# A change to a kernel

A Trainium2 kernel in raw Bass. Each change is traced through the code before it is run; then its result is given, and at the end why.

## The inputs

From the reference program:

~~~python
D_MODEL = 1024
BATCH = 1
SEQ = 2048
DEPTH = 1
CHUNK = 64
D_MIX = D_MODEL
EPS = 1e-5
NEG = -1e30
F_FLOOR = 1e-6
A_DK = 128
A_DV = 128
A_WIDTH = D_MIX // 2
A_HEADS = A_WIDTH // A_DV
A_CHUNK = 16
POOL_WINDOWS = (2, 4, 8, 16)
B_GROUPS = 4
B_WIDTH = D_MIX // 4
B_GDIM = B_WIDTH // B_GROUPS
C_WIDTH = D_MIX - A_WIDTH - B_WIDTH
C_HEAD_DIM = 64
C_Q_HEADS = C_WIDTH // C_HEAD_DIM
C_KV_HEADS = 2
C_KV_WIDTH = C_KV_HEADS * C_HEAD_DIM
WINDOW = 128
N_PREV_CHUNKS = WINDOW // CHUNK - 1
D_IN = 3 * A_WIDTH + B_WIDTH + C_WIDTH + 2 * C_KV_WIDTH + D_MIX
ALPHA = (2.0 * DEPTH) ** 0.25
BETA = (8.0 * DEPTH) ** -0.25
kernel_name = 'hybrid_hgrn2_pool_swa_sink_deepnorm'
_drawn_inputs = setup_inputs
def setup_inputs(seed: int = 0) -> dict:
    key = jax.random.key(seed)
    ks = jax.random.split(key, 12)
    f32 = jnp.float32
    x = jax.random.normal(ks[0], (BATCH, SEQ, D_MODEL), f32)
    w_in = jax.random.normal(ks[1], (DEPTH, D_MODEL, D_IN), f32) * D_MODEL ** -0.5
    b_in = 0.02 * jax.random.normal(ks[2], (DEPTH, D_IN), f32)
    lb_logits = 0.5 * jax.random.normal(ks[3], (DEPTH, A_WIDTH), f32)
    a_norm_gain = 1.0 + 0.05 * jax.random.normal(ks[4], (DEPTH, A_WIDTH), f32)
    pool_w = jax.random.normal(ks[5], (DEPTH, B_GROUPS, B_GDIM, B_GDIM), f32) * B_GDIM ** -0.5
    pool_scale = 1.0 + 0.05 * jax.random.normal(ks[6], (DEPTH, B_WIDTH), f32)
    attn_sinks = 0.5 * jax.random.normal(ks[7], (DEPTH, C_Q_HEADS), f32)
    w_out = jax.random.normal(ks[8], (DEPTH, D_MIX, D_MODEL), f32) * (D_MIX ** -0.5) * BETA
    b_out = 0.02 * jax.random.normal(ks[9], (DEPTH, D_MODEL), f32)
    ln_gain = 1.0 + 0.05 * jax.random.normal(ks[10], (DEPTH, D_MODEL), f32)
    ln_bias = 0.02 * jax.random.normal(ks[11], (DEPTH, D_MODEL), f32)
    return {'x': x, 'w_in': w_in, 'b_in': b_in, 'lb_logits': lb_logits,
            'a_norm_gain': a_norm_gain, 'pool_w': pool_w, 'pool_scale': pool_scale,
            'attn_sinks': attn_sinks, 'w_out': w_out, 'b_out': b_out,
            'ln_gain': ln_gain, 'ln_bias': ln_bias}
def setup_inputs(seed=0):
    import zlib
    import numpy as np
    out = dict(_drawn_inputs(seed))
    spreads = {}
    factors = {'b_in': 6.34,
     'a_norm_gain': 5.684,
     'pool_scale': 8.0,
     'attn_sinks': 8.0,
     'b_out': 3.5,
     'ln_bias': 2.835}
    for name, (base, spread) in spreads.items():
        noise = np.random.default_rng([zlib.crc32(name.encode()), seed]).standard_normal(out[name].shape)
        drawn = base * np.exp(spread * noise) if base else spread * noise
        out[name] = __import__('jax').numpy.asarray(drawn.astype(out[name].dtype))
    for name, factor in factors.items():
        out[name] = (out[name] * factor).astype(out[name].dtype)
    return out
~~~

## The kernel

This version passes the check below. Parts that the changes do not touch are left out, as marked.

~~~python
from contextlib import ExitStack
import numpy as np
import concourse.bass as bass
from concourse import mybir
F32 = mybir.dt.float32
F32R = mybir.dt.float32r
I32 = mybir.dt.int32
ALU = mybir.AluOpType
ACT = mybir.ActivationFunctionType
AX = mybir.AxisListType
P = 128
D = 1024
SEQ = 2048
TB = 512
BLOCKS = SEQ // TB
KT = D // P
A_HEADS, B_TILES, KV = 4, 2, 2
HD = 64
EPS = 1e-5
F_FLOOR = 1e-6
NEG = -1e30
ALPHA = 2.0 ** 0.25
SCALE = HD ** -0.5
EXP_CAP = 2.0 ** 60
POOL_WINDOWS = (2, 4, 8, 16)
PAD = 16
CHUNK = 128
CHUNKS = TB // CHUNK
PAIRS = TB // P
LEVELS = (8, 16, 32, 64)
IN_UNITS = 26
OUT_UNITS = 8
UNITS = IN_UNITS + OUT_UNITS
XP = KT // 2
ROWS = TB // P
U_CQ, U_CK, U_CV, U_B = 0, 2, 3, 4
U_HEAD = (6, 10, 14, 18)
U_LOGITS = 3
U_GATE = (9, 13, 17, 21, 22, 23, 24, 25)
CHAINS = tuple(sorted(U_GATE + U_HEAD + tuple(u + 1 for u in U_HEAD)))
M_C, M_B, M_A = 0, 2, 4
PR_BIN, PR_LB, PR_GAIN, PR_PSC, PR_SINK = 0, 26, 30, 34, 36
PR_N = 40
K_ID, K_MEAN, K_R16, K_R128, K_PEN, K_CORR, K_WINV, K_MASK = 0, 128, 256, 768, 1280, 1408, 1440, 1442
K_N = K_MASK + 128 + 4 * 64
def column_order():
# ... lines 47 to 50 left out
    k0, v0, z0 = c0 + c, c0 + c + kv, c0 + c + 2 * kv
    def heads(base, g):
        return np.concatenate([base + (j * 2 + g) * HD + np.arange(HD) for j in range(KV)])
    tiles = [heads(c0, 0), heads(c0, 1), k0 + np.arange(P), v0 + np.arange(P)]
# ... lines 55 to 61 left out
def mixing_order():
    tiles = [2 * 256 + 256 + np.concatenate([(j * 2 + g) * HD + np.arange(HD) for j in range(KV)]) for g in range(2)]
    tiles += [512 + t * P + np.arange(P) for t in range(B_TILES)]
    return tiles + [h * P + np.arange(P) for h in range(A_HEADS)]
def constants():
    k = np.zeros((P, K_N), np.float32)
    t = np.arange(TB)
    k[:, K_ID:K_ID + P] = np.eye(P)
    k[:, K_MEAN:K_MEAN + P] = 1.0 / P
    k[:, K_R16:K_R16 + TB] = t % 16 != 0
    k[:, K_R128:K_R128 + TB] = t % CHUNK != 0
    k[0:HD, K_PEN:K_PEN + HD] = NEG
    for g, w in enumerate(POOL_WINDOWS):
        rows = slice((g % 2) * HD, (g % 2) * HD + HD)
        k[rows, K_CORR + (g // 2) * PAD:K_CORR + (g // 2 + 1) * PAD] = w / np.minimum(np.arange(PAD) + 1, w)
        k[rows, K_WINV + g // 2] = 1.0 / w
    s, tt = np.arange(P)[:, None], np.arange(P)[None, :]
    k[:, K_MASK:K_MASK + P] = (s // 8 == tt // 8) & (s <= tt)
    for n, lv in enumerate(LEVELS):
        upper = (tt // lv % 2 == 1)[0]
        m = (s // (2 * lv) == tt // (2 * lv)) & (s // lv % 2 == 0)
        k[:, K_MASK + P + 64 * n:K_MASK + P + 64 * (n + 1)] = m[:, upper]
    return k
def schedule():
    table = [([], []) for _ in range(UNITS)]
    MID, AFTER = 0, 1
    def put(n, half, *step):
        table[n][half].append(step)
# ... lines 90 to 118 left out
    return table
def unit_bank(n):
    return n if n < 4 else n % 2
def w_slot(u):
    u %= UNITS
    return 1 if u == UNITS - 1 else u % 3
HEAD_PIECES = [("w", 0), ("w", 1), ("w", 2)]
SPLITS = [[("w", n + 3)] for n in range(IN_UNITS)]
SPLITS += [[("x", XP + j), ("w", IN_UNITS + 3 + j)] for j in range(XP)]
SPLITS += [[], [("w", 33)], [("w", 34)], [("w", 35), ("w", 36)]]
BODY_PIECES = [p for after in SPLITS for p in after]
AHEAD_LOADS = 2
PER = {
    "unit_done": UNITS, "w_hi": UNITS, "w_lo": UNITS, "x_hi": XP, "x_lo": XP,
    "proj_taken": IN_UNITS, "e_ready": 16, "d_ready": 16, "sig_ready": 16, "sig_used": 8,
    "floored": A_HEADS, "logf_ready": A_HEADS, "diff_ready": 6 * A_HEADS, "exp_ready": 6 * A_HEADS,
    "prep_done": A_HEADS, "turned": 16, "scores_done": 16, "turn_taken": 16, "scores_taken": 16,
# ... lines 136 to 144 left out
AHEAD = ("y_taken", "out_landed")
def trunk_kernel(nc, xt, xr, w, params, consts, pool_w, b_out, ln_gain, ln_bias, out):
    S_TABLE = schedule()
    with ExitStack() as ctx:
        def sb(name, shape, dt=F32):
            return ctx.enter_context(nc.sbuf_tensor(name, shape, dt))
        def bank(n):
            return ctx.enter_context(nc.psum_tensor(f"bank{n}", [P, 512], F32))
        sem = {name: ctx.enter_context(nc.semaphore(name)) for name in PER}
        raw_in = [ctx.enter_context(nc.semaphore(f"raw_in{i}")) for i in range(2)]
        first_x_in = [ctx.enter_context(nc.semaphore(f"first_x_in{j}")) for j in range(XP)]
        params_in = ctx.enter_context(nc.semaphore("params_in"))
        consts_in = ctx.enter_context(nc.semaphore("consts_in"))
        rest_in = ctx.enter_context(nc.semaphore("rest_in"))
        dve_ready = ctx.enter_context(nc.semaphore("dve_setup"))
        act_ready = ctx.enter_context(nc.semaphore("act_setup"))
        dve_step = ctx.enter_context(nc.semaphore("dve_step"))
        act_step = ctx.enter_context(nc.semaphore("act_step"))
        banks = [bank(n) for n in range(8)]
# ... lines 164 to 173 left out
        kc = sb("kc", [P, K_N])
# ... lines 175 to 193 left out
        heads = [sb(f"heads{i}", [P, 10, TB]) for i in range(2)]
        N_Q8, N_K8, N_L, N_QIN, N_KEND, N_EIN, N_V = 0, 1, 2, 6, 7, 8, 9
        state = sb("state", [P, A_HEADS, P])
        kv_nat = [sb(f"kv_nat{i}", [P, 2 * P]) for i in range(2)]
        sct = [sb(f"sct{i}", [P, P]) for i in range(2)]
        osq = [sb(f"osq{i}", [P, TB]) for i in range(2)]
        kt_ = sb("kt_", [P, HD + TB])
        vt_ = sb("vt_", [P, HD + TB])
        qt = [heads[1][:, i, :] for i in range(2)]
        v_win = [heads[1][:, 2 + i, :] for i in range(2)]
        prob = [heads[1][:, 4 + i, :] for i in range(2)]
        pt = heads[1][:, 6, :]
        cmax = sb("cmax", [P, 2, 4])
        nm = sb("nm", [P, 2, 4])
        es = sb("es", [P, 2, 4])
# ... lines 209 to 219 left out
        def nth(b, name, n):
            return b * PER[name] + (n + (PER[name] if name in AHEAD else 0))
        def nth_before(b, name, n):
            return b * PER[name] + n
        def used_event(n):
            if n in U_GATE:
                return "mix_ready", U_GATE.index(n) + 1
            return "sig_used", 1 + [u for u in CHAINS if u not in U_GATE].index(n)
        block = ctx.enter_context(nc.Block())
        @block.sync
        def _(sp):
            pieces = HEAD_PIECES + BODY_PIECES + BODY_PIECES[:AHEAD_LOADS]
            def load(b, i):
                kind, n = pieces[i]
                if i >= 2:
                    k2, n2 = pieces[i - 2]
                    if b is None:
                        sp.wait_ge(sem[f"{k2}_lo"], n2 + 1)
                    else:
                        if i - 2 >= len(HEAD_PIECES) + len(BODY_PIECES):
                            n2 += PER[f"{k2}_lo"]
                        sp.wait_ge(sem[f"{k2}_lo"], nth(b, f"{k2}_lo", n2 + 1))
                src = w[n % UNITS] if kind == "w" else xt[b + 1, n - XP]
                sp.dma_start(raw[i % 2][:], src).then_inc(raw_in[i % 2], 16)
            load(None, 0)
            for j in range(XP):
                sp.dma_start(mixed[:, 2 * j:2 * j + 2, :], xt[0, j].rearrange("p (a t) -> p a t", a=2)).then_inc(first_x_in[j], 16)
            load(None, 1)
            sp.dma_start(par[:], params).then_inc(params_in, 16)
            load(None, 2)
            sp.dma_start(kc[:], consts).then_inc(consts_in, 16)
            for i in range(len(HEAD_PIECES), len(HEAD_PIECES) + AHEAD_LOADS):
                load(None, i)
            with sp.Fori(0, BLOCKS) as b:
                for i in range(len(HEAD_PIECES) + AHEAD_LOADS, len(pieces)):
                    load(b, i)
                    if pieces[i] == ("w", 26):
                        sp.wait_ge(sem["chunk_done"], nth(b, "chunk_done", 12))
                        sp.wait_ge(sem["out_landed"], nth_before(b, "out_landed", 16 * ROWS))
                    if pieces[i] in (("w", 26), ("w", 27)):
                        for s in range(2 * pieces[i][1] - 52, 2 * pieces[i][1] - 50):
                            sp.dma_start(rows[:, s, :], xr[b, s]).then_inc(sem["x_in"], 16)
                for i in range(2):
                    sp.wait_ge(sem["pool_row"], nth(b, "pool_row", i + 1))
                    sp.dma_start(out[b, i], rows[:, i, :]).then_inc(sem["out_landed"], 16)
                    sp.wait_ge(sem["dve_row"], nth(b, "dve_row", i + 1))
                    sp.dma_start(out[b, 2 + i], rows[:, 2 + i, :]).then_inc(sem["out_landed"], 16)
            sp.wait_ge(sem["out_landed"], PER["out_landed"] * (BLOCKS + 1))
            total = len(HEAD_PIECES) + AHEAD_LOADS + BLOCKS * len(BODY_PIECES)
            for i in range(2):
                sp.wait_ge(raw_in[i], 16 * ((total + 1 - i) // 2))
        @block.gpsimd
        def _(pool):
            pool.sem_inc(sem["out_landed"], PER["out_landed"])
            pool.wait_ge(rest_in, 16 * 7)
            with pool.Fori(0, BLOCKS) as b:
                for s in range(2):
                    pool.wait_ge(sem["scaled"], nth(b, "scaled", s + 1))
                    nc.gpsimd.tensor_tensor(rows[:, s, :], rows[:, s, :], beta[:], ALU.add).then_inc(sem["pool_row"], 1)
        @block.tensor
        def _(pe):
# ... lines 281 to 285 left out
                    pe.wait_ge(sem["y_taken"], nth_before(b, "y_taken", n + 1))
# ... lines 287 to 295 left out
                        pe.wait_ge(sem["y_taken"], nth_before(b, "y_taken", 2 * ROWS))
# ... lines 297 to 304 left out
                mm.then_inc(sem["unit_done"], 1)
            def project_out(b, n, mid):
# ... lines 307 to 315 left out
                for j in range(2):
                    if j == 1:
                        mid()
                    for s in range(ROWS):
                        if n == IN_UNITS and j == 0:
                            if s < 2:
                                pe.wait_ge(sem["proj_taken"], nth(b, "proj_taken", IN_UNITS - 1 + s))
                            elif s == 2:
                                pe.wait_ge(sem["scores_taken"], nth(b, "scores_taken", 16))
                            else:
                                pe.wait_ge(sem["turn_taken"], nth(b, "turn_taken", 16))
                        for step, (mx, wx) in enumerate(((mix_hi, w_hi), (mix_hi, w_lo), (mix_lo, w_hi))):
                            mm = nc.tensor.matmul(banks[4 * half + s][:], mx[:, 2 * kp + j, s * P:s * P + P],
                                                  wx[ws][:, j * 512:j * 512 + 512],
                                                  start=(kp == 0 and j == 0 and step == 0),
                                                  stop=(kp == 3 and j == 1 and step == 2))
                mm.then_inc(sem["unit_done"], 1)
            def v_turn(b, e):
                if e == 0:
                    pe.wait_ge(sem["proj_taken"], nth(b, "proj_taken", U_CV + 1))
                for p in range(PAIRS):
                    mm = nc.tensor.transpose(banks[2 + e][:, p * P:p * P + P], vt_[:, p * P + e * HD:p * P + e * HD + P], ident)
                mm.then_inc(sem["v_turned"], 1)
            def logits(b, p):
                for j in range(KV):
                    r = slice(j * HD, j * HD + HD)
                    for e in range(2):
                        at = p * P + e * HD
                        for g in range(2):
                            mm = nc.tensor.matmul(banks[6 + j][e * HD:e * HD + HD, g * P:g * P + P],
                                                  qt[g][r, at:at + HD], kt_[r, at:at + P], start=True, stop=True)
                mm.then_inc(sem["logits_done"], 1)
            def p_turn(b, p):
                pe.wait_ge(sem["p_ready"], nth(b, "p_ready", p + 1))
                if p:
                    pe.wait_ge(sem["pt_taken"], nth(b, "pt_taken", p))
                for h in range(4):
                    mm = nc.tensor.transpose(banks[4][:, h * P:h * P + P], prob[p % 2][:, h * P:h * P + P], ident)
                mm.then_inc(sem["p_turned"], 1)
            def attend(b, p):
                pe.wait_ge(sem["pt_taken"], nth(b, "pt_taken", p + 1))
                if p == 0:
                    pe.wait_ge(sem["v_taken"], nth(b, "v_taken", 2))
                else:
                    pe.wait_ge(sem["attend_taken"], nth(b, "attend_taken", p))
                pv = pt.rearrange("k (j g e t) -> k j g e t", j=2, g=2, e=2)
                ov = banks[5][:, 0:2 * P].rearrange("d (g e t) -> d g e t", g=2, e=2)
                for j in range(KV):
                    r = slice(j * HD, j * HD + HD)
                    for e in range(2):
                        mm = nc.tensor.matmul(ov[r, :, e, :], v_win[e][:, p * P + j * HD:p * P + j * HD + HD],
                                              pv[:, j, :, e, :], start=True, stop=True)
                mm.then_inc(sem["attend_done"], 1)
            def pool_mix(b, t):
                pe.wait_ge(rest_in, 16 * 7)
                pe.wait_ge(sem["pooled"], nth(b, "pooled", t + 1))
                pe.wait_ge(sem["v_taken"], nth(b, "v_taken", t + 1))
                nc.tensor.matmul(banks[2 + t][:], pw[:, t, :], pooled[t][:], start=True, stop=True).then_inc(sem["pool_done"], 1)
            def chunk_scores(b, h, c):
                i = h * CHUNKS + c
# ... lines 376 to 384 left out
                nc.tensor.transpose(banks[3][:, 0:P], hb[:, N_KEND, t], ident)
                nc.tensor.transpose(banks[3][:, P:2 * P], hb[:, N_V, t], ident).then_inc(sem["turned"], 1)
                if i:
                    pe.wait_ge(sem["scores_taken"], nth(b, "scores_taken", i))
                nc.tensor.matmul(banks[2][:, 0:P], hb[:, N_K8, t], hb[:, N_Q8, t], start=True, stop=True)
                for n, lv in enumerate(LEVELS):
                    upper = hb[:, N_L + n, t].rearrange("d (g two t) -> d g two t", two=2, t=lv)[:, :, 1, :]
                    mm = nc.tensor.matmul(banks[2][:, P + 64 * n:P + 64 * n + 64], hb[:, N_L + n, t], upper, start=True, stop=True)
                mm.then_inc(sem["scores_done"], 1)
            def chunk_out(b, h, c):
                i = h * CHUNKS + c
# ... lines 396 to 406 left out
                nc.tensor.matmul(banks[4][:, 0:P], vn, sct[i % 2][:], start=True, stop=False)
                nc.tensor.matmul(banks[4][:, 0:P], state[:, h, :], hb[:, N_QIN, t], start=False, stop=True).then_inc(sem["chunk_done"], 1)
            def norm(b, h):
                pe.wait_ge(sem["o_taken"], nth(b, "o_taken", h * CHUNKS + CHUNKS))
                if h:
                    pe.wait_ge(sem["mean_taken"], nth(b, "mean_taken", h))
                nc.tensor.matmul(banks[6][:], mean_w, osq[h % 2][:], start=True, stop=True).then_inc(sem["mean_done"], 1)
            steps = {"v_turn": v_turn, "logits": logits, "p_turn": p_turn, "attend": attend, "pool_mix": pool_mix,
                     "chunk_scores": chunk_scores, "chunk_out": chunk_out, "norm": norm}
            def run(b, todo):
                for name, *at in todo:
                    if name in steps:
                        steps[name](b, *at)
            with pe.Fori(0, BLOCKS) as b:
                for n in range(UNITS):
                    (project if n < IN_UNITS else project_out)(b, n, lambda: run(b, S_TABLE[n][0]))
                    run(b, S_TABLE[n][1])
        @block.scalar
        def _(act):
            own = [0]
            def counted():
                own[0] += 1
                return 1
            act.preload_act_table_set("natural_log_exp_and_others")
            def high_x(j, src):
                j %= XP
                nc.scalar.activation(xt_hi[:, 2 * j:2 * j + 2, :], src, ACT.Copy).then_inc(sem["x_hi"], 1)
            def high_w(u, src):
                nc.scalar.activation(w_hi[w_slot(u)][:], src[:], ACT.Copy).then_inc(sem["w_hi"], 1)
            landed_count = [0, 0]
            def split_high(b, i, kind, n):
                landed_count[i % 2] += 1
                if b is None:
                    act.wait_ge(raw_in[i % 2], 16 * landed_count[i % 2])
                else:
                    act.wait_ge(raw_in[i % 2], b * (8 * len(BODY_PIECES)) + 16 * landed_count[i % 2])
                if kind == "x":
                    high_x(n, raw[i % 2][:].rearrange("p (a t) -> p a t", a=2))
                else:
                    high_w(n, raw[i % 2])
# ... lines 447 to 455 left out
                act.dma_start(pw[r, g // 2, r], pool_w[g]).then_inc(rest_in, 16)
            for dst, src in ((bout, b_out), (gain, ln_gain), (beta, ln_bias)):
                act.dma_start(dst[:], src.partition_broadcast(P)).then_inc(rest_in, 16)
            nc.scalar.activation(lb_tmp[:, 1, :], lb_tmp[:, 0, :], ACT.Exp).then_inc(act_ready, 1)
            act.wait_ge(dve_ready, 2)
            act.wait_ge(params_in, 16)
            def bias(n):
                return par[:, PR_BIN + n:PR_BIN + n + 1]
            def take_unit(b, n):
                src = banks[unit_bank(n)][:]
                if n in CHAINS:
                    c = CHAINS.index(n)
                    if c >= 2:
                        name, count = used_event(CHAINS[c - 2])
                        act.wait_ge(sem[name], nth(b, name, count))
                    if n not in U_HEAD:
                        nc.scalar.activation(lin[c % 2][:], src, ACT.Identity, bias=bias(n))
                    nc.scalar.activation(sig[c % 2][:], src, ACT.Exp, bias=nbin[:, n:n + 1], scale=-1.0).then_inc(sem["proj_taken"], 1)
                    return
                if n < U_CK:
                    dst = qt[n - U_CQ]
                elif n == U_CK:
                    dst = kt_[:, HD:HD + TB]
                elif n == U_CV:
                    dst = vt_[:, HD:HD + TB]
                elif n < U_HEAD[0]:
                    dst = ub[:, n - U_B, PAD:PAD + TB]
                else:
                    h = U_HEAD.index(n - 2)
                    dst = heads[h % 2][:, N_V, :]
                    if h == 1:
                        act.wait_ge(sem["attend_done"], nth(b, "attend_done", PAIRS))
                    elif h >= 2:
                        act.wait_ge(sem["chunk_done"], nth(b, "chunk_done", 4 * (h - 1)))
                nc.scalar.activation(dst, src, ACT.Identity, bias=bias(n)).then_inc(sem["proj_taken"], 1)
            def sigmoid(b, c):
                act.wait_ge(sem["d_ready"], nth(b, "d_ready", c + 1))
                nc.scalar.activation(sig[c % 2][:], sig[c % 2][:], ACT.Ln).then_inc(act_step, counted())
                act.wait_ge(act_step, own[0])
                nc.scalar.activation(sig[c % 2][:], sig[c % 2][:], ACT.Exp, scale=-1.0).then_inc(sem["sig_ready"], 1)
            def v_turn(b, e):
                act.wait_ge(sem["v_turned"], nth(b, "v_turned", e + 1))
                nc.scalar.activation(v_win[e], banks[2 + e][:], ACT.Copy).then_inc(sem["v_taken"], 1)
            def logits(b, p):
                act.wait_ge(sem["max_ready"], nth(b, "max_ready", p + 1))
                for h in range(4):
                    j, g = divmod(h, 2)
                    nc.scalar.activation(prob[p % 2][:, h * P:h * P + P], banks[6 + j][:, g * P:g * P + P], ACT.Exp,
                                         bias=nm[:, p % 2, h:h + 1], scale=SCALE, accum_out=den[:, p % 2, h:h + 1])
                ins = nc.scalar.activation(es[:, p % 2, :], es[:, p % 2, :], ACT.Exp)
                ins.then_inc(sem["p_exp"], 1)
            def p_turn(b, p):
                act.wait_ge(sem["p_turned"], nth(b, "p_turned", p + 1))
                if p:
                    act.wait_ge(sem["attend_done"], nth(b, "attend_done", p))
                nc.scalar.activation(pt, banks[4][:], ACT.Copy).then_inc(sem["pt_taken"], 1)
            def attend(b, p):
                act.wait_ge(sem["attend_done"], nth(b, "attend_done", p + 1))
                nc.scalar.activation(mixed[:, M_C:M_C + 2, p * P:p * P + P], banks[5][:, 0:2 * P].rearrange("d (g t) -> d g t", g=2),
                                     ACT.Copy).then_inc(sem["attend_taken"], 1)
                if p == PAIRS - 1:
                    for buf in (kt_, vt_):
                        ins = nc.scalar.activation(buf[:, 0:HD], buf[:, TB:TB + HD], ACT.Copy)
                    ins.then_inc(sem["carry_done"], 1)
            def pool_mix(b, t):
                act.wait_ge(sem["pool_done"], nth(b, "pool_done", t + 1))
                nc.scalar.activation(mixed[:, M_B + t, :], banks[2 + t][:], ACT.Copy,
                                     scale=par[:, PR_PSC + t:PR_PSC + t + 1]).then_inc(sem["pool_taken"], 1)
            def log_decay(b, h):
                act.wait_ge(sem["floored"], nth(b, "floored", h + 1))
                nc.scalar.activation(logf[:], logf[:], ACT.Ln).then_inc(sem["logf_ready"], 1)
            def exponentials(b, h):
# ... lines 528 to 531 left out
                nc.scalar.activation(hb[:, N_EIN, :], b128[:], ACT.Exp)
                nc.scalar.activation(hb[:, N_K8, :], hb[:, N_K8, :], ACT.Exp, scale=-1.0).then_inc(sem["exp_ready"], 1)
                for n, lv in enumerate(LEVELS):
                    act.wait_ge(sem["diff_ready"], nth(b, "diff_ready", base + 2 + n))
# ... lines 536 to 541 left out
            def chunk_scores(b, h, c):
                i = h * CHUNKS + c
                act.wait_ge(sem["turned"], nth(b, "turned", i + 1))
                if i >= 2:
                    act.wait_ge(sem["chunk_done"], nth(b, "chunk_done", i - 1))
                nc.scalar.activation(kv_nat[i % 2][:], banks[3][:, 0:2 * P], ACT.Copy).then_inc(sem["turn_taken"], 1)
            def chunk_out(b, h, c):
                i = h * CHUNKS + c
                t = slice(c * CHUNK, c * CHUNK + CHUNK)
                act.wait_ge(sem["chunk_done"], nth(b, "chunk_done", i + 1))
                if h >= 2 and c == 0:
                    act.wait_ge(sem["mean_done"], nth(b, "mean_done", h - 1))
                    act.wait_ge(sem["norm_done"], nth(b, "norm_done", h - 1))
                nc.scalar.activation(mixed[:, M_A + h, t], banks[4][:, 0:P], ACT.Copy)
                nc.scalar.activation(osq[h % 2][:, t], banks[4][:, 0:P], ACT.Square).then_inc(sem["o_taken"], 1)
            def norm(b, h):
                act.wait_ge(sem["mean_done"], nth(b, "mean_done", h + 1))
                nc.scalar.activation(osq[h % 2][:], banks[6][:], ACT.Ln, bias=eps[:]).then_inc(sem["mean_taken"], 1)
                act.wait_ge(sem["mean_taken"], nth(b, "mean_taken", h + 1))
                nc.scalar.activation(osq[h % 2][:], osq[h % 2][:], ACT.Exp, scale=-0.5).then_inc(sem["inv_ready"], 1)
            steps = {"v_turn": v_turn, "logits": logits, "p_turn": p_turn, "attend": attend, "pool_mix": pool_mix, "sigmoid": sigmoid,
                     "log_decay": log_decay, "exponentials": exponentials, "chunk_scores": chunk_scores, "chunk_out": chunk_out, "norm": norm}
            def run(b, todo):
                for name, *at in todo:
                    if name in steps:
                        steps[name](b, *at)
            with act.Fori(0, BLOCKS) as b:
                i = len(HEAD_PIECES)
                for n in range(UNITS):
                    run(b, S_TABLE[n][0])
                    act.wait_ge(sem["unit_done"], nth(b, "unit_done", n + 1))
                    if n < IN_UNITS:
                        take_unit(b, n)
# ... lines 575 to 578 left out
                for half in range(2):
                    two = slice(2 * half, 2 * half + 2)
                    act.wait_ge(sem["var_ready"], nth(b, "var_ready", half + 1))
                    nc.scalar.activation(rstd[:, two], mv[:, two, 1], ACT.Ln, bias=eps[:]).then_inc(act_step, counted())
                    act.wait_ge(act_step, own[0])
                    nc.scalar.activation(rstd[:, two], rstd[:, two], ACT.Exp, scale=-0.5).then_inc(sem["rstd_ready"], 1)
                    if half == 0:
                        act.wait_ge(sem["nmr_ready"], nth(b, "nmr_ready", 1))
                        for s in range(2):
                            nc.scalar.activation(rows[:, s, :], rows[:, s, :], ACT.Identity, bias=nmr[:, s:s + 1],
                                                 scale=rstd[:, s:s + 1]).then_inc(sem["normed"], 1)
                act.sem_clear(act_step)
                own[0] = 0
        @block.vector
        def _(dve):
            own = [0]
            def counted():
                own[0] += 1
                return 1
            dve.sem_inc(sem["y_taken"], PER["y_taken"])
            for buf in (pw, state, sct[0], sct[1], kt_, vt_, ub):
                nc.vector.memset(buf[:], 0.0).then_inc(dve_step, counted())
            nc.vector.memset(eps[:], EPS).then_inc(dve_step, counted())
            def split_low(b, i, kind, n):
                if b is None:
                    dve.wait_ge(sem[f"{kind}_hi"], n + 1)
                else:
                    dve.wait_ge(sem[f"{kind}_hi"], nth(b, f"{kind}_hi", n + 1))
                if kind == "w":
                    nc.vector.tensor_tensor(w_lo[w_slot(n)][:], raw[i % 2][:], w_hi[w_slot(n)][:].bitcast(F32), ALU.subtract).then_inc(sem["w_lo"], 1)
                else:
                    low_x(n % XP, raw[i % 2][:].rearrange("p (a t) -> p a t", a=2))
            def low_x(j, src):
                pair = slice(2 * j, 2 * j + 2)
                nc.vector.tensor_tensor(xt_lo[:, pair, :], src, xt_hi[:, pair, :].bitcast(F32), ALU.subtract).then_inc(sem["x_lo"], 1)
            split_low(None, 0, *HEAD_PIECES[0])
            for j in range(XP):
# ... lines 616 to 622 left out
            split_low(None, 2, *HEAD_PIECES[2])
            nc.vector.tensor_scalar(nbin[:], par[:, PR_BIN:PR_BIN + IN_UNITS], -1.0, None, ALU.mult).then_inc(dve_step, counted())
            nc.vector.tensor_scalar(nsink[:], par[:, PR_SINK:PR_SINK + 4], -1.0, None, ALU.mult).then_inc(dve_step, counted())
            dve.wait_ge(act_ready, 1)
            nc.vector.reciprocal(lb_tmp[:, 2, :], lb_tmp[:, 1, :]).then_inc(dve_step, counted())
# ... lines 628 to 630 left out
            nc.vector.tensor_tensor(lb[:], lb_tmp[:, 2, :], lb_tmp[:, 2, :], ALU.subtract).then_inc(dve_step, counted())
            dve.wait_ge(dve_step, own[0])
            nc.vector.tensor_scalar(lb[:], lb[:], 0.0, None, ALU.max).then_inc(dve_step, counted())
            dve.wait_ge(dve_step, own[0])
            nc.vector.tensor_scalar(one_lb[:], lb[:], -1.0, 1.0, ALU.mult, ALU.add).then_inc(dve_ready, 1)
            dve.wait_ge(dve_ready, 2)
            dve.sem_clear(dve_step)
            own[0] = 0
            def start_sigmoid(b, c):
                dve.wait_ge(sem["proj_taken"], nth(b, "proj_taken", CHAINS[c] + 1))
                nc.vector.tensor_scalar(sig[c % 2][:], sig[c % 2][:], EXP_CAP, 1.0, ALU.min, ALU.add).then_inc(sem["d_ready"], 1)
            def use_sigmoid(b, c):
                n = CHAINS[c]
# ... lines 644 to 659 left out
                if n in U_HEAD:
                    h = U_HEAD.index(n)
                    nc.vector.tensor_scalar(s, s, one_lb[:, h:h + 1], lb[:, h:h + 1], ALU.mult, ALU.add).then_inc(dve_step, counted())
                    dve.wait_ge(dve_step, own[0])
                    nc.vector.tensor_scalar(logf[:], s, F_FLOOR, None, ALU.max).then_inc(sem["floored"], 1)
                    nc.vector.tensor_scalar(k[:], s, -1.0, 1.0, ALU.mult, ALU.add).then_inc(sem["sig_used"], 1)
                else:
                    nc.vector.tensor_tensor(q[:], x, s, ALU.mult).then_inc(sem["sig_used"], 1)
            def windows(b, t):
# ... lines 669 to 672 left out
                u = ub[:, t, :]
                nc.vector.tensor_tensor(a[:, 1:n], u[:, 1:n], u[:, 0:n - 1], ALU.add).then_inc(dve_step, counted())
                dve.wait_ge(dve_step, own[0])
                r = hi_ if t == 0 else slice(0, P)
                nc.vector.tensor_tensor(c[r, 3:n], a[r, 3:n], a[r, 1:n - 2], ALU.add).then_inc(dve_step, counted())
                dve.wait_ge(dve_step, own[0])
                if t == 1:
                    nc.vector.tensor_tensor(a[:, 7:n], c[:, 7:n], c[:, 3:n - 4], ALU.add).then_inc(dve_step, counted())
                    dve.wait_ge(dve_step, own[0])
                    nc.vector.tensor_tensor(c[hi_, 15:n], a[hi_, 15:n], a[hi_, 7:n - 8], ALU.add).then_inc(dve_step, counted())
                    dve.wait_ge(dve_step, own[0])
                for r, s in ((lo_, a), (hi_, c)):
                    nc.vector.tensor_tensor(s[r, PAD:2 * PAD], s[r, PAD:2 * PAD],
                                                 kc[r, K_CORR + t * PAD:K_CORR + (t + 1) * PAD], ALU.mult).then_inc(dve_step, counted())
                dve.wait_ge(dve_step, own[0])
                for r, s in ((lo_, a), (hi_, c)):
# ... lines 689 to 695 left out
                nc.vector.memset(kc[:, K_CORR + t * PAD:K_CORR + (t + 1) * PAD], 1.0)
            def logits(b, p):
                dve.wait_ge(sem["logits_done"], nth(b, "logits_done", p + 1))
                if p == 0:
                    dve.wait_ge(consts_in, 16)
                    for j in range(KV):
                        v = banks[6 + j][:, 0:2 * P].rearrange("q (g s) -> q g s", g=2)
                        nc.vector.tensor_tensor(v, v, kc[:, K_PEN:K_PEN + P].unsqueeze(1).broadcast_to([P, 2, P]), ALU.add).then_inc(dve_step, counted())
                    dve.wait_ge(dve_step, own[0])
                    nc.vector.memset(kc[:, K_PEN:K_PEN + P], 0.0).then_inc(dve_step, counted())
                for j in range(KV):
                    nc.vector.tensor_reduce(cmax[:, p % 2, 2 * j:2 * j + 2],
                                                 banks[6 + j][:, 0:2 * P].rearrange("q (g s) -> q g s", g=2), AX.X, ALU.max).then_inc(dve_step, counted())
                dve.wait_ge(dve_step, own[0])
                nc.vector.scalar_tensor_tensor(out=nm[:, p % 2, :], in0=cmax[:, p % 2, :], scalar=-SCALE, in1=nsink[:],
                                                    op0=ALU.mult, op1=ALU.min).then_inc(dve_step, counted())
                dve.wait_ge(dve_step, own[0])
                nc.vector.tensor_tensor(es[:, p % 2, :], nm[:, p % 2, :], nsink[:], ALU.subtract).then_inc(sem["max_ready"], 1)
            def normalise(b, p):
                dve.wait_ge(sem["p_exp"], nth(b, "p_exp", p + 1))
                nc.vector.tensor_tensor(den[:, p % 2, :], den[:, p % 2, :], es[:, p % 2, :], ALU.add).then_inc(dve_step, counted())
                dve.wait_ge(dve_step, own[0])
                nc.vector.reciprocal(rden[:, p % 2, :], den[:, p % 2, :]).then_inc(dve_step, counted())
                dve.wait_ge(dve_step, own[0])
                v = prob[p % 2].rearrange("q (h s) -> q h s", h=4)
                nc.vector.tensor_tensor(v, v, rden[:, p % 2, :].unsqueeze(2).broadcast_to([P, 4, P]), ALU.mult).then_inc(sem["p_ready"], 1)
            def differences(b, h):
                hb = heads[h % 2]
# ... lines 724 to 728 left out
                if h >= 2:
                    dve.wait_ge(sem["chunk_done"], nth(b, "chunk_done", 4 * (h - 1)))
                nc.vector.tensor_tensor_scan(b16[:], kc[:, K_R16:K_R16 + TB], logf[:], 0.0, ALU.mult, ALU.add).then_inc(dve_step, counted())
                dve.wait_ge(dve_step, own[0])
                nc.vector.tensor_tensor_scan(b128[:], kc[:, K_R128:K_R128 + TB], logf[:], 0.0, ALU.mult, ALU.add).then_inc(dve_step, counted())
                dve.wait_ge(dve_step, own[0])
                def minus(dst, src, seg, at, n=None):
                    n = n or seg
                    v = src[:].rearrange("d (g t) -> d g t", t=seg)
                    return nc.vector.tensor_tensor(dst.rearrange("d (g t) -> d g t", t=seg)[:, :, 0:n], v[:, :, 0:n],
                                                   v[:, :, at:at + 1].broadcast_to([P, TB // seg, n]), ALU.subtract)
# ... lines 740 to 777 left out
            def chunk_out(b, h, c):
                i = h * CHUNKS + c
                dve.wait_ge(sem["chunk_done"], nth(b, "chunk_done", i + 1))
                last = c * CHUNK + CHUNK - 1
                nc.vector.scalar_tensor_tensor(out=state[:, h, :], in0=state[:, h, :], scalar=heads[h % 2][:, N_EIN, last:last + 1],
                                               in1=banks[5][:, 0:P], op0=ALU.mult, op1=ALU.add).then_inc(sem["state_ready"], 1)
            def norm(b, h):
                dve.wait_ge(sem["inv_ready"], nth(b, "inv_ready", h + 1))
                m = mixed[:, M_A + h, :]
                nc.vector.scalar_tensor_tensor(out=m, in0=m, scalar=par[:, PR_GAIN + h:PR_GAIN + h + 1], in1=osq[h % 2][:],
                                               op0=ALU.mult, op1=ALU.mult).then_inc(sem["norm_done"], 1)
            def residual(b, s):
                dve.wait_ge(rest_in, 16 * 7)
                dve.wait_ge(sem["x_in"], nth(b, "x_in", 16 * ROWS))
                nc.vector.scalar_tensor_tensor(out=rows[:, s, :], in0=rows[:, s, :], scalar=ALPHA, in1=bout[:],
                                                    op0=ALU.mult, op1=ALU.add).then_inc(dve_step, counted())
            def take_two(b, half, s0):
                cols = slice(512 * half, 512 * half + 512)
                for s in (s0, s0 + 1):
                    r = rows[:, s, cols]
                    nc.vector.tensor_tensor(r, banks[4 * half + s][:], r, ALU.add).then_inc(sem["y_taken"], 1)
                for s in (s0, s0 + 1):
                    dve.wait_ge(sem["y_taken"], nth(b, "y_taken", 4 * half + s + 1))
                    nc.vector.bn_stats(stats[:, s, half, :], rows[:, s, cols]).then_inc(dve_step, counted())
            def take_rows(b, half):
                dve.wait_ge(sem["unit_done"], nth(b, "unit_done", IN_UNITS + 4))
                dve.wait_ge(dve_step, own[0])
                for s in (0, 2):
                    take_two(b, half, s)
            def moments(s0):
                two = slice(s0, s0 + 2)
                dve.wait_ge(dve_step, own[0])
                for s in (s0, s0 + 1):
                    nc.vector.bn_aggr(mv[:, s, :], stats[:, s, :, :].rearrange("p a c -> p (a c)")).then_inc(dve_step, counted())
                dve.wait_ge(dve_step, own[0])
                nc.vector.tensor_scalar(nmr[:, two], mv[:, two, 0], -1.0, None, ALU.mult).then_inc(sem["var_ready"], 1)
            def last_rows(b):
                dve.wait_ge(sem["unit_done"], nth(b, "unit_done", UNITS))
                take_two(b, 1, 0)
                moments(0)
                take_two(b, 1, 2)
                dve.wait_ge(sem["rstd_ready"], nth(b, "rstd_ready", 1))
                nc.vector.tensor_tensor(nmr[:, 0:2], nmr[:, 0:2], rstd[:, 0:2], ALU.mult).then_inc(sem["nmr_ready"], 1)
                moments(2)
                for s in range(2):
                    dve.wait_ge(sem["normed"], nth(b, "normed", s + 1))
                    nc.vector.tensor_tensor(rows[:, s, :], rows[:, s, :], gain[:], ALU.mult).then_inc(sem["scaled"], 1)
                dve.wait_ge(sem["var_ready"], nth(b, "var_ready", 2))
                for s in (2, 3):
                    nc.vector.scalar_tensor_tensor(out=rows[:, s, :], in0=rows[:, s, :], scalar=nmr[:, s:s + 1], in1=gain[:],
                                                   op0=ALU.add, op1=ALU.mult).then_inc(dve_step, counted())
                    if s == 2:
                        dve.wait_ge(sem["rstd_ready"], nth(b, "rstd_ready", 2))
                    dve.wait_ge(dve_step, own[0])
                    nc.vector.scalar_tensor_tensor(out=rows[:, s, :], in0=rows[:, s, :], scalar=rstd[:, s:s + 1], in1=beta[:],
                                                   op0=ALU.mult, op1=ALU.add).then_inc(sem["dve_row"], 1)
            steps = {"windows": windows, "logits": logits, "normalise": normalise, "differences": differences, "products": products,
                     "use_sigmoid": use_sigmoid, "chunk_scores": chunk_scores, "chunk_out": chunk_out, "norm": norm,
                     "residual": residual, "take_rows": take_rows}
            def run(b, todo):
                for name, *at in todo:
                    if name in steps:
                        steps[name](b, *at)
            with dve.Fori(0, BLOCKS) as b:
# ... lines 842 to 844 left out
                    if n in CHAINS:
                        start_sigmoid(b, CHAINS.index(n))
                    for piece in SPLITS[n]:
                        split_low(b, i, *piece)
                        i += 1
                    run(b, S_TABLE[n][1])
                last_rows(b)
                dve.sem_clear(dve_step)
                own[0] = 0
def kernel(x, w_in, b_in, lb_logits, a_norm_gain, pool_w, pool_scale, attn_sinks, w_out, b_out, ln_gain, ln_bias):
    import concourse.bacc as _bacc
    from concourse.bass_utils import run_bass_kernel_spmd as _run
    x, w_in, w_out = np.asarray(x)[0], np.asarray(w_in)[0], np.asarray(w_out)[0]
    xt = x.reshape(BLOCKS, TB, XP, 2, P).transpose(0, 2, 4, 3, 1).reshape(BLOCKS, XP, P, 2 * TB)
    xt = np.concatenate([xt, xt[:1]])
    xr = x.reshape(BLOCKS, ROWS, P, D)
    cols = column_order()
    w_units = [w_in[:, c].reshape(KT, P, P).transpose(1, 0, 2).reshape(P, KT * P) for c in cols]
    wo = w_out[np.concatenate(mixing_order())].reshape(4, 2, P, 2, 512)
    w_units += [wo[kp, :, :, half].transpose(1, 0, 2).reshape(P, 1024) for half in range(2) for kp in range(4)]
    params = np.concatenate([
        np.asarray(b_in)[0][np.stack(cols)].T,
        np.asarray(lb_logits)[0].reshape(A_HEADS, P).T,
        np.asarray(a_norm_gain)[0].reshape(A_HEADS, P).T,
        np.asarray(pool_scale)[0].reshape(B_TILES, P).T,
        np.broadcast_to(np.asarray(attn_sinks)[0][None, :], (P, 4)),
    ], axis=1)
    arrays = {"xt": xt, "xr": xr, "w": np.stack(w_units), "params": params, "consts": constants(),
              "pool_w": np.asarray(pool_w)[0], "b_out": np.asarray(b_out)[0], "ln_gain": np.asarray(ln_gain)[0],
              "ln_bias": np.asarray(ln_bias)[0]}
    arrays = {name: np.ascontiguousarray(a) for name, a in arrays.items()}
    nc = _bacc.Bacc("TRN2", target_bir_lowering=False, num_devices=1)
    args = [nc.dram_tensor(name, a.shape, mybir.dt.from_np(a.dtype), kind="ExternalInput").ap() for name, a in arrays.items()]
    out = nc.dram_tensor("out", (BLOCKS, ROWS, P, D), F32, kind="ExternalOutput").ap()
    trunk_kernel(nc, *args, out)
    r = _run(nc, [arrays], core_ids=[0])
    return r.results[0]["out"].reshape(1, SEQ, D)
~~~

## The check

Each version is built for the chip and then run in the instruction-level simulator with its race detector on. The run must end, and the outputs must be finite and agree with the reference within bounds. A version can fail by a data race, a semaphore race, a deadlock, NaN or inf, wrong values, a read of memory that it has not written, or a refusal by the build. The simulator fills memory that was never written with NaN and refuses most reads of bytes that still belong to an earlier tile.

## Change 1, to the kernel above

~~~diff
--- before.py
+++ after.py
@@ -70,7 +70,7 @@
     k[:, K_MEAN:K_MEAN + P] = 1.0 / P
     k[:, K_R16:K_R16 + TB] = t % 16 != 0
     k[:, K_R128:K_R128 + TB] = t % CHUNK != 0
-    k[0:HD, K_PEN:K_PEN + HD] = NEG
+    k[:, K_PEN:K_PEN + HD] = NEG
     for g, w in enumerate(POOL_WINDOWS):
         rows = slice((g % 2) * HD, (g % 2) * HD + HD)
         k[rows, K_CORR + (g // 2) * PAD:K_CORR + (g // 2 + 1) * PAD] = w / np.minimum(np.arange(PAD) + 1, w)
@@ -122,11 +122,12 @@
 def w_slot(u):
     u %= UNITS
     return 1 if u == UNITS - 1 else u % 3
-HEAD_PIECES = [("w", 0), ("w", 1), ("w", 2)]
-SPLITS = [[("w", n + 3)] for n in range(IN_UNITS)]
+HEAD_PIECES = [("w", 0), ("w", 1), ("w", 2), ("w", 3)]
+SPLITS = [[]] + [[("w", n + 3)] for n in range(1, IN_UNITS)]
 SPLITS += [[("x", XP + j), ("w", IN_UNITS + 3 + j)] for j in range(XP)]
 SPLITS += [[], [("w", 33)], [("w", 34)], [("w", 35), ("w", 36)]]
-BODY_PIECES = [p for after in SPLITS for p in after]
+AFTER_NEXT_0 = ("w", UNITS + 3)
+BODY_PIECES = [p for after in SPLITS for p in after] + [AFTER_NEXT_0]
 AHEAD_LOADS = 2
 PER = {
     "unit_done": UNITS, "w_hi": UNITS, "w_lo": UNITS, "x_hi": XP, "x_lo": XP,
@@ -199,7 +200,7 @@
         osq = [sb(f"osq{i}", [P, TB]) for i in range(2)]
         kt_ = sb("kt_", [P, HD + TB])
         vt_ = sb("vt_", [P, HD + TB])
-        qt = [heads[1][:, i, :] for i in range(2)]
+        qt = heads[1][:, 0:2, :].rearrange("p a t -> p (a t)")
         v_win = [heads[1][:, 2 + i, :] for i in range(2)]
         prob = [heads[1][:, 4 + i, :] for i in range(2)]
         pt = heads[1][:, 6, :]
@@ -248,7 +249,7 @@
             sp.dma_start(par[:], params).then_inc(params_in, 16)
             load(None, 2)
             sp.dma_start(kc[:], consts).then_inc(consts_in, 16)
-            for i in range(len(HEAD_PIECES), len(HEAD_PIECES) + AHEAD_LOADS):
+            for i in range(3, len(HEAD_PIECES) + AHEAD_LOADS):
                 load(None, i)
             with sp.Fori(0, BLOCKS) as b:
                 for i in range(len(HEAD_PIECES) + AHEAD_LOADS, len(pieces)):
@@ -341,9 +342,8 @@
                     r = slice(j * HD, j * HD + HD)
                     for e in range(2):
                         at = p * P + e * HD
-                        for g in range(2):
-                            mm = nc.tensor.matmul(banks[6 + j][e * HD:e * HD + HD, g * P:g * P + P],
-                                                  qt[g][r, at:at + HD], kt_[r, at:at + P], start=True, stop=True)
+                        mm = nc.tensor.matmul(banks[6 + j][:, e * P:e * P + P], qt[r, 2 * at:2 * at + P],
+                                              kt_[r, at:at + P], start=True, stop=True)
                 mm.then_inc(sem["logits_done"], 1)
             def p_turn(b, p):
                 pe.wait_ge(sem["p_ready"], nth(b, "p_ready", p + 1))
@@ -358,13 +358,13 @@
                     pe.wait_ge(sem["v_taken"], nth(b, "v_taken", 2))
                 else:
                     pe.wait_ge(sem["attend_taken"], nth(b, "attend_taken", p))
-                pv = pt.rearrange("k (j g e t) -> k j g e t", j=2, g=2, e=2)
+                pv = pt.rearrange("k (j e g t) -> k j e g t", j=2, e=2, g=2)
                 ov = banks[5][:, 0:2 * P].rearrange("d (g e t) -> d g e t", g=2, e=2)
                 for j in range(KV):
                     r = slice(j * HD, j * HD + HD)
                     for e in range(2):
                         mm = nc.tensor.matmul(ov[r, :, e, :], v_win[e][:, p * P + j * HD:p * P + j * HD + HD],
-                                              pv[:, j, :, e, :], start=True, stop=True)
+                                              pv[:, j, e, :, :], start=True, stop=True)
                 mm.then_inc(sem["attend_done"], 1)
             def pool_mix(b, t):
                 pe.wait_ge(rest_in, 16 * 7)
@@ -421,6 +421,7 @@
                 for n in range(UNITS):
                     (project if n < IN_UNITS else project_out)(b, n, lambda: run(b, S_TABLE[n][0]))
                     run(b, S_TABLE[n][1])
+            pe.sem_inc(sem["unit_done"], 1)
         @block.scalar
         def _(act):
             own = [0]
@@ -459,6 +460,8 @@
             nc.scalar.activation(lb_tmp[:, 1, :], lb_tmp[:, 0, :], ACT.Exp).then_inc(act_ready, 1)
             act.wait_ge(dve_ready, 2)
             act.wait_ge(params_in, 16)
+            act.wait_ge(sem["unit_done"], 1)
+            split_high(None, 3, *HEAD_PIECES[3])
             def bias(n):
                 return par[:, PR_BIN + n:PR_BIN + n + 1]
             def take_unit(b, n):
@@ -473,7 +476,8 @@
                     nc.scalar.activation(sig[c % 2][:], src, ACT.Exp, bias=nbin[:, n:n + 1], scale=-1.0).then_inc(sem["proj_taken"], 1)
                     return
                 if n < U_CK:
-                    dst = qt[n - U_CQ]
+                    dst = qt.rearrange("p (c g t) -> p c g t", g=2, t=HD)[:, :, n - U_CQ, :]
+                    src = src.rearrange("p (c t) -> p c t", t=HD)
                 elif n == U_CK:
                     dst = kt_[:, HD:HD + TB]
                 elif n == U_CV:
@@ -499,8 +503,8 @@
             def logits(b, p):
                 act.wait_ge(sem["max_ready"], nth(b, "max_ready", p + 1))
                 for h in range(4):
-                    j, g = divmod(h, 2)
-                    nc.scalar.activation(prob[p % 2][:, h * P:h * P + P], banks[6 + j][:, g * P:g * P + P], ACT.Exp,
+                    j, e = divmod(h, 2)
+                    nc.scalar.activation(prob[p % 2][:, h * P:h * P + P], banks[6 + j][:, e * P:e * P + P], ACT.Exp,
                                          bias=nm[:, p % 2, h:h + 1], scale=SCALE, accum_out=den[:, p % 2, h:h + 1])
                 ins = nc.scalar.activation(es[:, p % 2, :], es[:, p % 2, :], ACT.Exp)
                 ins.then_inc(sem["p_exp"], 1)
@@ -583,6 +587,8 @@
                     act.wait_ge(act_step, own[0])
                     nc.scalar.activation(rstd[:, two], rstd[:, two], ACT.Exp, scale=-0.5).then_inc(sem["rstd_ready"], 1)
                     if half == 0:
+                        act.wait_ge(sem["unit_done"], nth(b + 1, "unit_done", 1))
+                        split_high(b, i, *AFTER_NEXT_0)
                         act.wait_ge(sem["nmr_ready"], nth(b, "nmr_ready", 1))
                         for s in range(2):
                             nc.scalar.activation(rows[:, s, :], rows[:, s, :], ACT.Identity, bias=nmr[:, s:s + 1],
@@ -634,6 +640,7 @@
             dve.wait_ge(dve_step, own[0])
             nc.vector.tensor_scalar(one_lb[:], lb[:], -1.0, 1.0, ALU.mult, ALU.add).then_inc(dve_ready, 1)
             dve.wait_ge(dve_ready, 2)
+            split_low(None, 3, *HEAD_PIECES[3])
             dve.sem_clear(dve_step)
             own[0] = 0
             def start_sigmoid(b, c):
@@ -699,13 +706,13 @@
                 if p == 0:
                     dve.wait_ge(consts_in, 16)
                     for j in range(KV):
-                        v = banks[6 + j][:, 0:2 * P].rearrange("q (g s) -> q g s", g=2)
-                        nc.vector.tensor_tensor(v, v, kc[:, K_PEN:K_PEN + P].unsqueeze(1).broadcast_to([P, 2, P]), ALU.add).then_inc(dve_step, counted())
+                        v = banks[6 + j][:, 0:P]
+                        nc.vector.tensor_tensor(v, v, kc[:, K_PEN:K_PEN + P], ALU.add).then_inc(dve_step, counted())
                     dve.wait_ge(dve_step, own[0])
                     nc.vector.memset(kc[:, K_PEN:K_PEN + P], 0.0).then_inc(dve_step, counted())
                 for j in range(KV):
                     nc.vector.tensor_reduce(cmax[:, p % 2, 2 * j:2 * j + 2],
-                                                 banks[6 + j][:, 0:2 * P].rearrange("q (g s) -> q g s", g=2), AX.X, ALU.max).then_inc(dve_step, counted())
+                                                 banks[6 + j][:, 0:2 * P].rearrange("q (e s) -> q e s", e=2), AX.X, ALU.max).then_inc(dve_step, counted())
                 dve.wait_ge(dve_step, own[0])
                 nc.vector.scalar_tensor_tensor(out=nm[:, p % 2, :], in0=cmax[:, p % 2, :], scalar=-SCALE, in1=nsink[:],
                                                     op0=ALU.mult, op1=ALU.min).then_inc(dve_step, counted())
@@ -811,7 +818,7 @@
                     nc.vector.bn_aggr(mv[:, s, :], stats[:, s, :, :].rearrange("p a c -> p (a c)")).then_inc(dve_step, counted())
                 dve.wait_ge(dve_step, own[0])
                 nc.vector.tensor_scalar(nmr[:, two], mv[:, two, 0], -1.0, None, ALU.mult).then_inc(sem["var_ready"], 1)
-            def last_rows(b):
+            def last_rows(b, i):
                 dve.wait_ge(sem["unit_done"], nth(b, "unit_done", UNITS))
                 take_two(b, 1, 0)
                 moments(0)
@@ -819,6 +826,7 @@
                 dve.wait_ge(sem["rstd_ready"], nth(b, "rstd_ready", 1))
                 nc.vector.tensor_tensor(nmr[:, 0:2], nmr[:, 0:2], rstd[:, 0:2], ALU.mult).then_inc(sem["nmr_ready"], 1)
                 moments(2)
+                split_low(b, i, *AFTER_NEXT_0)
                 for s in range(2):
                     dve.wait_ge(sem["normed"], nth(b, "normed", s + 1))
                     nc.vector.tensor_tensor(rows[:, s, :], rows[:, s, :], gain[:], ALU.mult).then_inc(sem["scaled"], 1)
@@ -848,7 +856,7 @@
                         split_low(b, i, *piece)
                         i += 1
                     run(b, S_TABLE[n][1])
-                last_rows(b)
+                last_rows(b, i)
                 dve.sem_clear(dve_step)
                 own[0] = 0
 def kernel(x, w_in, b_in, lb_logits, a_norm_gain, pool_w, pool_scale, attn_sinks, w_out, b_out, ln_gain, ln_bias):
@@ -867,7 +875,7 @@
         np.asarray(lb_logits)[0].reshape(A_HEADS, P).T,
         np.asarray(a_norm_gain)[0].reshape(A_HEADS, P).T,
         np.asarray(pool_scale)[0].reshape(B_TILES, P).T,
-        np.broadcast_to(np.asarray(attn_sinks)[0][None, :], (P, 4)),
+        np.repeat(np.repeat(np.asarray(attn_sinks)[0].reshape(KV, 2).T, HD, axis=0), 2, axis=1),
     ], axis=1)
     arrays = {"xt": xt, "xr": xr, "w": np.stack(w_units), "params": params, "consts": constants(),
               "pool_w": np.asarray(pool_w)[0], "b_out": np.asarray(b_out)[0], "ln_gain": np.asarray(ln_gain)[0],
~~~

### Trace

1. The hunks in order.
- `constants`: the NEG penalty now fills all 128 partitions of `K_PEN` columns 0:64.
- Piece lists: `HEAD_PIECES` gains w3. `SPLITS[0]` is empty and `AFTER_NEXT_0 = ("w", 37)` ends the body.
- `qt`: one [128, 1024] view of `heads[1]` slots 0 and 1.
- SP: prologue loads are 3, 4, 5.
- PE `logits`: one matmul per (j, e), with 128 output partitions.
- PE `attend`: `pt` is read as (j e g t).
- PE: `sem_inc(unit_done, 1)` after its loop.
- ACT setup: waits `unit_done` 1, then splits piece 3.
- ACT `take_unit`: strided write to `qt`.
- ACT `logits`: reads columns e*P.
- ACT tail: waits the next block's unit 0, then splits w37.
- DVE: `split_low` of piece 3 in setup and of w37 in `last_rows`; the penalty and max use the new layout.
- Host: the sink columns are rebuilt for the new layout.

2. `qt` layout. The write is `qt.rearrange("p (c g t) -> p c g t", g=2, t=HD)[:, :, n - U_CQ, :]`, giving [128, 8, 64]. The source bank seen as (c t) is also [128, 8, 64]. PE reads `qt[r, 2 * at:2 * at + P]` with at = p*128 + e*64. For p=0, e=1 this is 128:256, chunk 1. For p=3, e=1 it is 896:1024, chunk 7. Each read holds g=0 then g=1 of one chunk. Shapes and bytes agree, and the slots were already `qt`'s.

3. Unit 0 now writes slot 1 as well as slot 0. Can head 3 of the previous block still be reading `N_K8` (slot 1)? ACT's `chunk_out` for h=3 waits `chunk_done` 16 before that block's tail. The PE score matmuls reading slots 0 and 1 precede those increments, and the Trainium skill's TensorE page says matmuls complete in program order. ACT issues unit 0's write later. Unit 1 writes the other g halves on the same engine. PE's `v_turn` e=0 waits `proj_taken` 4, which covers both writes, but `schedule` is left out, so whether `v_turn` precedes `logits` is not visible; the change does not touch it.

4. Logits matmul: K=64 at start partition 0 or 64, M=128, N=128, output `banks[6 + j][:, e * P:e * P + P]`. Operand sizes are legal. The two row tiles j=0 and j=1 write banks 6 and 7, so no bank is shared by different row tiles. The e=1 `start=True` clears bits across bank 6, but each group is one matmul and nothing accumulates. The footprint per bank is still 0:256 on all partitions.

5. Values. A logit is at partition g*64+t, column e*128+s. For the very first chunk (e=0, p=0) keys 0:64 do not exist for either g, so the penalty needs all partitions and columns 0:64. The add covers `banks[6 + j][:, 0:P]` with `K_PEN` 0:128, whose upper 64 columns are zero. The reduce puts the maximum in 2j+e. Sinks: `reshape(KV, 2).T` gives [g, j]; repeating rows 64 times and columns twice gives [128, 4], column 2j+e, value sink[2j+g]. That matches `nm`, `es` and `den`. The only PSUM tensor operand is `v`; the other input is in SBUF.

6. After the transpose, bank 4 columns h*128 with h=2j+e hold (g t). `pv[:, j, e, :, :]` is [128, 2, 64], matching `ov[r, :, e, :]` of [64, 2, 64]. `banks[5]` keeps (g e t), so ACT's copy to `mixed` is right for both heads. The new layout is consistent from end to end.

7. Piece counts. The body is 25 (w4..w28) + 8 + 4 + 1 = 38, and its w pieces are w4..w37, 34 in number, equal to `PER["w_lo"]`. Indices are 4..41, 19 per raw buffer, matching `8 * len(BODY_PIECES)` = 304 = 19*16. SP runs i = 6..43. Load 43 waits on piece 41 (w37): `w_lo` 34b+38. DVE's count after block b is 4+34(b+1) = 34b+38. The final total is 4+2+152 = 158; each `raw_in` ends at 79 loads, 3+4*19 = 79.

8. Index i in the tail. ACT begins at `len(HEAD_PIECES)` = 4 and takes 37 pieces in the unit loop, if the omitted lines count as DVE's visible `i += 1` does. Then w37 has i=41, raw[1], and SP loads index 41 there. DVE's initial value stands in lines 842 to 844, left out.

9. Slots. `w_slot(37)` = 0, last holding w34 for the next unit 0. ACT waits `nth(b + 1, "unit_done", 1)` = 34b+35 before overwriting `w_hi[0]`. DVE waits `w_hi` 34b+38, which follows that wait. w35 and w36 occupy slots 1 and 2. In the prologue w3 goes to slot 0 after `unit_done` 1.

10. Is the prologue a cycle? PE unit 0 needs x and w0, whose splits stand earlier on ACT and DVE. `dve_ready` is raised before DVE's new `split_low`. SP's load 3 waits `w_lo` 2, load 4 waits 3, and load 5 waits 4, which arrives after unit 0; piece 3 was issued before. Lines of `project` are left out, but no printed line makes unit 0 depend on the loop bodies.

11. Is the tail a cycle? ACT has already given `rstd_ready` 1 when it waits for PE's next unit 0. That unit waits `y_taken`; even the full 8 comes from `take_two(b, 1, 2)`, before DVE waits for anything from ACT's tail. ACT then waits `nmr_ready` 1 and later `var_ready` 2; both are given before DVE's `split_low` of w37. SP waits at load 43 for that split before its output DMAs, while unit 0 needs no output DMA. The chain moves. MID steps of unit 0 are in the omitted `schedule`.

12. Last block: no unit 0 follows, so `pe.sem_inc(sem["unit_done"], 1)` raises 136 to 137, and ACT's wait for 34*3+35 = 137 is met. Can this increment stand in for unit 33's? DVE and ACT wait for 136, and unit 32 leaves 135. The Trainium skill's PSUM page says a sequencer instruction waits only for dispatch of earlier matmuls, so on silicon the early increment could make 136 while unit 33 drains. Whether `sem_inc` is such a bare sequencer operation, and whether the loop exit or any step in `S_TABLE[33][1]` holds it back, is not printed. This stays a real possibility of a semaphore race, not a shown failure.

13. Added neighbours: `split_low(None, 3, ...)` stands before `dve.sem_clear(dve_step)` and increments only `w_lo`, so `own` is untouched. ACT's tail split touches neither `act_step` nor `own`. `raw[1]` is reloaded only after `w_lo` 34b+38.

14. Weighing: layout, counts, slot reuse and both new dependency loops close. The riskiest new access is the write of w37 over slot 0 while PE may read w34, closed by `act.wait_ge(sem["unit_done"], nth(b + 1, "unit_done", 1))`. The open point is the trailing `sem_inc`, which would show as a semaphore race if it is modelled as overtaking unit 33. The forecast is a pass, with that reservation.

Verdict before the run: it passes the check (chance of passing: 66 in 100).

### Result

The version failed with a semaphore race.

~~~text
SemaphoreRace: PE (I-1770) increments semaphore 100:unit_done from 136 to 137 and is not ordered after Activation (I-2497)'s wait for it >= 135, which can be met by PE (I-1739) (incremented it to 135) and also by this update: on hardware the wait may pass after either.
~~~

## Trying a fix

Step 12 found it: `pe.sem_inc(sem["unit_done"], 1)` is I-1770, 136 to 137, unordered after the matmul increments. The reported wait, ACT's 102 + 33 = 135 for unit 32, is exposed likewise. PE must see 136 first; that also covers the waits for 136.

~~~diff
--- before.py
+++ after.py
@@ -422,4 +422,5 @@
                     (project if n < IN_UNITS else project_out)(b, n, lambda: run(b, S_TABLE[n][0]))
                     run(b, S_TABLE[n][1])
+            pe.wait_ge(sem["unit_done"], BLOCKS * PER["unit_done"])
             pe.sem_inc(sem["unit_done"], 1)
         @block.scalar
~~~

The new wait needs all 4 * 34 = 136 matmul increments, so the step to 137 follows everything that the waits for 135 and 136 count. ACT's wait for 137 is still met, and PE's own matmuls give the 136, so no cycle is added. What remains is a second fault hidden by this one, such as the piece index that DVE starts from in left-out lines; the layout and counts recomputed in the trace speak for a pass. Chance of passing: 88 in 100.

The patched version passed the check.

The run confirms the cure: with PE's wait for 136 in front, the check passes; a chip was not tried. The wait stands after PE's loop and holds back nothing but the extra increment. It gives up only that increment's early issue, which ACT cannot use: it waits for 136 before its tail. All other parts of change 1 stay, and the doubt about DVE's first piece index did not show as a fault.

## Why change 1 failed

The deciding rule is the Trainium skill's PSUM page: semaphore operations are sequencer instructions, and the sequencer waits only until earlier matmuls are dispatched, not until they complete. Before the change each `unit_done` increment was attached to a unit's last matmul, and matmuls complete in program order.

A chip could be harmed (not run): at 135 the stray count makes 136, and DVE may read a bank of 4 to 7 that unit 33 is still writing, giving partial sums or a bank collision.

The trace in hindsight. Step 12 had the cause in hand and let it go: "Whether `sem_inc` is such a bare sequencer operation ... is not printed." The PSUM page it cited names semaphore operations in that class, and `pe.sem_inc` carries no matmul. It also tested only waits for 136, remarking that "unit 32 leaves 135", and never asked about ACT's own loop wait for unit 32. `project_out` issues 2 * 4 * 3 = 24 matmuls per unit, while the TensorE queue is 64 deep, so an increment ahead of two unfinished units is likely possible.

Step 14 then treated this hole as a reservation and forecast a pass. The wait on `nth(b + 1, "unit_done", 1)` that it named was sound: in the last block it asks for 137, which needs all the increments in whatever order. The exposed waits were those for lower counts. The layout and piece counts of steps 2 and 4 to 7 hold on recount, and the patched version passed with them unchanged.

To carry over. When a bare `sem_inc` is added behind matmuls that raise the same semaphore, check every wait still outstanding on it, not only the last: the increment may come before those matmuls complete. It is safe when it is ordered after the increments that such a wait counts, as by a wait for them in front of it, or after the wait itself.
